# A change to a kernel

A Trainium2 kernel in raw Bass. Each change is traced through the code before it is run; then its result is given, and at the end why.

## The inputs

From the reference program:

~~~python
D_MODEL = 1024
BATCH = 1
SEQ = 512
DEPTH = 2
D_MIX = D_MODEL
GROUP = D_MIX // 4
HEAD_DIM = 64
N_HEADS = GROUP // HEAD_DIM
D_IN = 10 * GROUP
CONV_WIDTH = 31
RET_CHUNK = 128
RET_ROT_THETA = 10000.0
MOBA_BLOCK = 256
MOBA_TOPK = 3
MOBA_QCHUNK = 64
ROPE_THETA = 500000.0
ROT_DIM = HEAD_DIM // 4
POOL_WINDOWS = (2, 4, 8, 16)
POOL_GROUP = GROUP // len(POOL_WINDOWS)
D_FF = -(-8 * D_MODEL // (3 * 256)) * 256
NEG = -1e30
kernel_name = "hybrid_parallel_conv_ret_moba_pool"
_drawn_inputs = setup_inputs
def setup_inputs(seed: int = 0) -> dict:
    key = jax.random.key(seed)
    ks = jax.random.split(key, 24)
    f32 = jnp.float32
    nrm = lambda k, shp, sc: jax.random.normal(k, shp, f32) * sc
    L = DEPTH
    return {
        "x": nrm(ks[0], (BATCH, SEQ, D_MODEL), 1.0),
        "attn_pre_g": 1.0 + nrm(ks[1], (L, D_MODEL), 0.05),
        "w_in": nrm(ks[2], (L, D_MODEL, D_IN), D_MODEL ** -0.5),
        "conv_w": nrm(ks[3], (L, CONV_WIDTH, GROUP), CONV_WIDTH ** -0.5),
        "conv_b": nrm(ks[4], (L, GROUP), 0.02),
        "conv_ln_g": 1.0 + nrm(ks[5], (L, GROUP), 0.05),
        "conv_ln_b": nrm(ks[6], (L, GROUP), 0.02),
        "ret_gn_g": 1.0 + nrm(ks[7], (L, GROUP), 0.05),
        "ret_gn_b": nrm(ks[8], (L, GROUP), 0.02),
        "pool_w": nrm(ks[9], (L, len(POOL_WINDOWS), POOL_GROUP, POOL_GROUP), POOL_GROUP ** -0.5),
        "pool_b": nrm(ks[10], (L, GROUP), 0.02),
        "pool_scale": 1.0 + nrm(ks[11], (L, GROUP), 0.1),
        "w_out": nrm(ks[12], (L, D_MIX, D_MODEL), D_MIX ** -0.5),
        "attn_post_g": 1.0 + nrm(ks[13], (L, D_MODEL), 0.05),
        "ffn_pre_g": 1.0 + nrm(ks[14], (L, D_MODEL), 0.05),
        "w_gate": nrm(ks[15], (L, D_MODEL, D_FF), D_MODEL ** -0.5),
        "w_up": nrm(ks[16], (L, D_MODEL, D_FF), D_MODEL ** -0.5),
        "w_down": nrm(ks[17], (L, D_FF, D_MODEL), D_FF ** -0.5),
        "ffn_post_g": 1.0 + nrm(ks[18], (L, D_MODEL), 0.05),
    }
def setup_inputs(seed=0):
    import zlib
    import numpy as np
    out = dict(_drawn_inputs(seed))
    spreads = {}
    factors = {'conv_ln_b': 4.734, 'ret_gn_b': 5.349, 'pool_b': 2.938}
    for name, (base, spread) in spreads.items():
        noise = np.random.default_rng([zlib.crc32(name.encode()), seed]).standard_normal(out[name].shape)
        drawn = base * np.exp(spread * noise) if base else spread * noise
        out[name] = __import__('jax').numpy.asarray(drawn.astype(out[name].dtype))
    for name, factor in factors.items():
        out[name] = (out[name] * factor).astype(out[name].dtype)
    return out
~~~

## The kernel

This version passes the check below. Parts that the changes do not touch are left out, as marked.

~~~python
import math
from contextlib import ExitStack
import concourse.bass as bass
from concourse import mybir
F32 = mybir.dt.float32
F16 = mybir.dt.float16
BF16 = mybir.dt.bfloat16
I32 = mybir.dt.int32
ALU = mybir.AluOpType
ACT = mybir.ActivationFunctionType
AX_X = mybir.AxisListType.X
P = 128
DM = 1024
S = 512
L = 2
KT = DM // P
HALF = S // 2
NT = S // P
G = DM // 4
HD = 64
NH = G // HD
CW = 31
# ... lines 23 to 25 left out
SLOT = 2048
PARTS = 4
RAW = SLOT // PARTS
NRAW = 8
EARLY = 2 * PARTS
QUADS = 32
W_SCALE = 1024.0
A_SCALE = 32.0
UNSCALE = 1.0 / (W_SCALE * A_SCALE)
# ... lines 35 to 45 left out
SLOTS = DN0 + N_DN
# ... lines 47 to 61 left out
UNIT_AT = {(slot, t): i for i, (slot, tiles) in enumerate(UNITS) for t in tiles}
FIRST_OF = {slot: min(UNIT_AT[slot, t] for t in TILES) for slot in range(SLOTS)}
LAST_OF = {slot: max(UNIT_AT[slot, t] for t in TILES) for slot in range(SLOTS)}
HIDDEN = [(slot - GU0, tiles) for slot, tiles in UNITS if GU0 <= slot < DN0]
HS_AT = ((1, 1), (0, 0), (1, 0), (0, 1))
HS_SUM = (1, 3, 2, 4)
HS_SIGN = (1.0, -1.0, 1.0, 1.0)
HIDDEN_AT = {(f, t): i for i, (f, tiles) in enumerate(HIDDEN) for t in tiles}
PAIR = (0, 2, 6, 4)
assert len(UNIT_AT) == NT * SLOTS
def fast(n):
    return n % SLOTS - GU0 in FAST
QUAD0, BEFORE, holder = [], [], {}
top = 0
for n in range(L * SLOTS):
    if fast(n) and any((top + q) % QUADS == QUADS - 1 for q in (1, 3, 5)):
        top += 1
    places = [(top + q) % QUADS for q in range(7 if fast(n) else 4)]
    QUAD0.append(top)
    BEFORE.append(max([holder[p] for p in places if p in holder], default=-1))
    for p in places:
        holder[p] = n
    top += len(places)
# ... lines 85 to 91 stand in the diff
    for i in range(FIRST_OF[GU0], FIRST_OF[DN0]):
        FREED_BY[l * NU + i] = []
        while n // SLOTS * NU + LAST_OF[BEFORE[n] % SLOTS] <= l * NU + i and BEFORE[n] // SLOTS == n // SLOTS:
            FREED_BY[l * NU + i].append(n)
            n += 1
    REST.append(range(n, min((l + 1) * SLOTS + 4, L * SLOTS)))
TICK0 = []
TICKS = 0
for slot, tiles in UNITS:
    TICK0.append(TICKS)
    TICKS += 2 * KT if slot < OUT0 or GU0 <= slot < DN0 else 4
OUT_TICK = TICK0[FIRST_OF[OUT0]]
GU_TICK = TICK0[FIRST_OF[GU0]]
DN_TICK = TICK0[UNIT_AT[DN0 + N_DN - DN_TAIL, 0]]
AT = [
    {
        ("pre_T", 2): 57, ("pre_T", 3): 58, ("moba_T", 0): 96, ("moba_T", 1): 107, ("moba_stage", 0): 124,
        ("moba_stage", 1): 134, ("moba_T", 2): 150, ("moba_stage", 2): 158, ("moba_stage", 3): 164,
        ("moba_stage", 4): 174, ("moba_stage", 5): 176, ("moba_Y", 0): 179, ("moba_T", 3): 180,
        ("moba_stage", 6): 184, ("conv_T", 0): 186, ("moba_stage", 7): 208, ("ret_T", 0): 211,
        ("conv_Y", 0): 211, ("ret_S", 0): 212, ("ret_O", 0): 217, ("ret_T", 1): 219, ("moba_stage", 8): 221,
        ("ret_S", 1): 225, ("ret_O", 1): 229, ("moba_stage", 9): 258, ("ret_T", 2): 277,
        ("moba_stage", 10): 280, ("ret_S", 2): 280, ("moba_stage", 11): 285, ("moba_Y", 1): 293,
# ... lines 115 to 134 left out
for name, cols in (("cw", 2 * CW), ("cb", 2),
# ... lines 136 to 138 left out
PARX = {}
PARX_COLS = 0
PARX_FROM = (("lng", "lng", 2, 1.0 / RS), ("lng_half", "lng", 2, 0.5 / RS), ("lnb_half", "lnb", 2, 0.5),
             ("gng", "gng", 2, 1.0 / RS), ("pbs", "pb", 2, 1.0))
for name, _, cols, _ in PARX_FROM:
    PARX[name] = PARX_COLS
    PARX_COLS += cols
CST = {}
CST_COLS = 0
for name, cols in (("ident", P), ("tri", P), ("ident16", P // 2),
                   ("neg16", P // 2), ("rqc", NT * NH * 32), ("rqs", NT * NH * 32),
                   ("rkc", NT * NH * 32), ("rks", NT * NH * 32), ("mc", NT * NH * 8), ("ms", NT * NH * 8),
                   ("adj", 2 * 16)):
    CST[name] = CST_COLS
    CST_COLS += cols
def trunk_program(nc, x, weights, params, gains, pool_w, consts, out):
    with ExitStack() as ctx:
        def sb(name, shape, dt=F32):
            return ctx.enter_context(nc.sbuf_tensor(name, shape, dt))
        def sem(name):
            return ctx.enter_context(nc.semaphore(name))
        xs = sb("xs", [P, NT, DM])
        hT = sb("hT", [P, 2, KT, S], F16)
# ... lines 162 to 174 stand in the diff
        par = sb("par", [P, L, PAR_COLS])
        parx = sb("parx", [P, L, PARX_COLS])
        bd = sb("bd", [P, L, 2, P])
        small = sb("small", [P, 172])
        ps = ctx.enter_context(nc.psum_tensor("ps", [P, 8 * 512], F32))
        bank = [ps[:, 512 * i:512 * (i + 1)] for i in range(8)]
        def C(name):
            at = CST[name]
            nxt = min([v for v in CST.values() if v > at] + [CST_COLS])
            return cst[:, at:nxt]
        ident, tri = C("ident"), C("tri")
        ident16, neg16 = C("ident16").bitcast(BF16), C("neg16").bitcast(BF16)
        fT = U[:, :].bitcast(F16).rearrange("p (h f t) -> p h f t", h=2, f=FT)
        def carve(buf, sizes):
            at, got = 0, []
            for n in sizes:
                got.append(buf[:, at:at + n])
                at += n
            return got
        (ycat_w, ubuf_w, rv_w, mv_w, mqk_w, mkT_w, mqT_w, o_w, th_w, state_w) = carve(
            U, [KT * S, 2 * (16 + S), NT * G, NT * G, 2 * 2 * G, 2 * S, 2 * 2 * P, 2 * G, 2 * HALF, 2 * P])
        ycat = ycat_w.bitcast(F16).rearrange("p (h k t) -> p h k t", h=2, k=KT)
        ubuf = ubuf_w.rearrange("p (c t) -> p c t", c=2)
# ... lines 198 to 207 left out
        sm = sm_w.rearrange("p (h t) -> p h t", h=4)
        pr_w, pT_w = gbc[:, 0, :], gbc[:, 1, :]
        pr = pr_w.rearrange("p (b t) -> p b t", b=2)
        pT = pT_w.rearrange("p (b j t) -> p b j t", b=2, j=NT)
        t2_w, t4_w, t8, pooled_w = carve(Z, [2 * (HALF + 14), 2 * (HALF + 12), HALF + 8, 2 * HALF])
        t2 = t2_w.rearrange("p (c t) -> p c t", c=2)
        t4 = t4_w.rearrange("p (c t) -> p c t", c=2)
        pooled = pooled_w.rearrange("p (c t) -> p c t", c=2)
        (rz_w, cn_w, yb_w, m1, m2, hb_w, ca_w, mo_w) = carve(
            E, [2 * HALF, 2 * G, 2 * HALF, 2 * HALF, 2 * HALF, 2 * (CW - 1 + S), 2 * HALF, 2 * G])
        mo = mo_w.rearrange("p (t c) -> p t c", t=2)
        rz = rz_w.rearrange("p (c t) -> p c t", c=2)
        cn = cn_w.rearrange("p (t c) -> p t c", t=2)
        ybuf = yb_w.rearrange("p (c t) -> p c t", c=2)
        hbuf = hb_w.rearrange("p (c t) -> p c t", c=2)
        cacc = ca_w.rearrange("p (c t) -> p c t", c=2)
        state = state_w.rearrange("p (c e) -> p c e", c=2)
        sil = R[:, 0:2 * S].rearrange("p (b t) -> p b t", b=2)
        fbuf = R[:, 2 * S:4 * S].rearrange("p (b t) -> p b t", b=2)
        m_at = 6 * HALF
        xn = [E[:, m_at:m_at + DM], E[:, 4672 - 4 - DM:4672 - 4]]
        h32 = U[:, 6656:6656 + 4 * DM].rearrange("p (i j k t) -> p i j k t", i=2, j=2, k=KT // 2)
# ... lines 230 to 235 stand in the diff
        def half(s):
            return slice(HALF * s, HALF * (s + 1))
        def span(tiles):
            return slice(P * tiles[0], P * (tiles[-1] + 1))
        def tok(t):
            return slice(P * t, P * (t + 1))
        def b256(b):
            return bank[b][:, :].rearrange("p (c t) -> p c t", c=2)
        def b128(b):
            return bank[b][:, :].rearrange("p (c t) -> p c t", c=4)
        def par_col(l, name, c):
            return par[:, l, PAR[name] + c:PAR[name] + c + 1]
        def px(l, name, c):
            return parx[:, l, PARX[name] + c:PARX[name] + c + 1]
        def pair(t):
            return ps[:, 512 * PAIR[t]:512 * (PAIR[t] + 2)]
        ident_in = sem("ident_in")
        gain_in = [sem(f"gain_in{b}") for b in range(2)]
        consts_in = sem("consts_in")
        params_in = sem("params_in")
        maps_in = sem("maps_in")
        x_in = [sem(f"x_in{t}") for t in range(NT)]
        zeros_sb = sem("zeros_sb")
        hi_split = sem("hi_split")
        lo_split = sem("lo_split")
# ... lines 261 to 307 left out
        mq_sb = sem("mq_sb")
        mk_sb = sem("mk_sb")
        mrot = sem("mrot")
        mv_sb = sem("mv_sb")
        mT_ps = sem("mT_ps")
        mkT_sb = sem("mkT_sb")
        mS_ps = sem("mS_ps")
        mM = sem("mM")
        mP = sem("mP")
        mPT_ps = sem("mPT_ps")
        mPT_sb = sem("mPT_sb")
        mPV = sem("mPV")
        mO_sb = sem("mO_sb")
        mY_ps = sem("mY_ps")
        moba_hi = sem("moba_hi")
        moba_y = sem("moba_y")
        sil_done = sem("sil_done")
        f_sb = sem("f_sb")
        f_hi = sem("f_hi")
        f_lo = sem("f_lo")
        dn_half = sem("dn_half")
        h32_in = sem("h32_in")
        h_sum = sem("h_sum")
# ... lines 331 to 336 stand in the diff
        u_sb = sem("u_sb")
        p7_ps = sem("p7_ps")
        v_sb = sem("v_sb")
        c12_ps = sem("c12_ps")
        c22_ps = sem("c22_ps")
        out_ready = sem("out_ready")
        stored = sem("stored")
        raw_in = [sem(f"raw_in{i}") for i in range(NRAW)]
        early_in = [sem(f"early_in{i}") for i in range(EARLY)]
        def unit_no(l, slot, s):
            return l * NU + UNIT_AT[(slot, 2 * s + 1)] + 1
        def tile_no(l, slot, t):
            return l * NU + UNIT_AT[(slot, t)] + 1
        def slot_free(n):
            return l_of(n) * NU + LAST_OF[n % SLOTS] + 1
        def l_of(n):
            return n // SLOTS
        def hs(l, s):
            return 2 * l + s + 1
        def ts(l, t):
            return NT * l + t + 1
        def ths(l, t, h):
            return NH * (NT * l + t) + h + 1
# ... lines 360 to 373 left out
                return two_halves(b), two_halves(b + 2)
            return bank[b][:, :], bank[b + 1][:, :]
        def like_gu(f, buf):
            return buf.rearrange("p (b t) -> p b t", b=2) if f in FAST else buf
        def fast_no(l, f):
            return FAST_NO[l * SLOTS + GU0 + f] + 1
        def quad(n, q, p):
            return ring[:, (QUAD0[n] + q) % QUADS, p, :]
        def quads2(n, q, p):
            at = (QUAD0[n] + q) % QUADS
            return ring[:, at:at + 2, p, :]
        def yno(kind, l, t):
            return NT * (2 * l + (kind == "fpost")) + t
        def xno(kind, l, t):
            return NT * (2 * l + (kind == "fpre")) + t
        def raw_part(i):
            return slice(RAW * i, RAW * (i + 1))
        def raw_home(n):
            if PARTS <= n < PARTS + EARLY:
                e = n - PARTS
                return ycat_w[:, raw_part(e)], early_in[e], 16
            m = n if n < PARTS else n - EARLY
            return raw[:, m % NRAW, :], raw_in[m % NRAW], 16 * (m // NRAW + 1)
# ... lines 397 to 402 stand in the diff
        block = ctx.enter_context(nc.Block())
        @block.sync
        def _(sp):
            def gain_load(g, l):
                sp.dma_start(gbc[:, g % 2, :], gains[l, g, :, :]).then_inc(gain_in[g % 2], 16)
            sp.dma_start(xs[:, 0, :], x[tok(0), :]).then_inc(x_in[0], 16)
            gain_load(1, 0)
            sp.dma_start(ident, consts[:, 0:P]).then_inc(ident_in, 16)
            sp.dma_start(xs[:, 1, :], x[tok(1), :]).then_inc(x_in[1], 16)
            for n in range(PARTS * L * SLOTS):
                l, at = n // (PARTS * SLOTS), n % (PARTS * SLOTS)
                if n == PARTS:
                    sp.dma_start(par[:, :, :], params).then_inc(params_in, 16)
                dst, landed, _ = raw_home(n)
                if n >= NRAW + PARTS + EARLY:
                    sp.wait_ge(lo_split, raw_freed(n - NRAW))
# ... lines 419 to 424 stand in the diff
                if n == 3 * PARTS - 1:
                    sp.dma_start(cst[:, P:], consts[:, P:]).then_inc(consts_in, 16)
                    sp.wait_ge(dve_tick, 1)
                    for i in range(L):
                        for g in range(4):
                            r = slice(HD * (g % 2), HD * (g % 2) + HD)
                            sp.dma_start(bd[r, i, g // 2, r], pool_w[i, g, :, :]).then_inc(maps_in, 16)
                if at == PARTS * (GU0 + 3) - 1:
                    sp.wait_ge(mPT_ps, ths(l, NT - 1, NH - 1))
                    gain_load(0, l)
                    sp.wait_ge(mPV, ths(l, NT - 1, NH - 1))
                    gain_load(3, l)
                if at == PARTS * (GU0 + 20) - 1:
                    sp.wait_ge(x_upd, yno("post", l, NT - 1) + 1)
                    gain_load(2, l)
                    if l + 1 < L:
                        sp.wait_ge(xn_sb, xno("fpre", l, NT - 1) + 1)
                        gain_load(1, l + 1)
            for i in range(2 * NT):
                t, cols = i // 2, slice(512 * (i % 2), 512 * (i % 2 + 1))
                sp.wait_ge(out_ready, i + 1)
                sp.dma_start(out[tok(t), cols], xs[:, t, cols]).then_inc(stored, 16)
            sp.wait_ge(stored, 32 * NT)
        SCALED = L * (len(PARX_FROM) + 1)
        @block.gpsimd
        def _(pool):
            pool.wait_ge(params_in, 16)
            for l in range(L):
                for name, source, cols, scale in PARX_FROM:
                    nc.gpsimd.tensor_scalar(parx[:, l, PARX[name]:PARX[name] + cols],
                                            par[:, l, PAR[source]:PAR[source] + cols], scale, 1.0, ALU.mult,
                                            ALU.mult).then_inc(setup_done, 1)
            for l in range(L):
                cw = par[:, l, PAR["cw"]:PAR["cw"] + 2 * CW]
                nc.gpsimd.tensor_scalar(cw, cw, 0.5 * UNSCALE, 1.0, ALU.mult, ALU.mult).then_inc(setup_done, 1)
            pool.wait_ge(setup_done, SCALED)
            for l in range(L):
# ... lines 462 to 467 stand in the diff
            freed_by = [None] * 8
            def take(b, sem, value):
                if freed_by[b] is not None:
                    pe.wait_ge(*freed_by[b])
                freed_by[b] = (sem, value)
            def split3(dst, w, a, first, last, weights_still, **kw):
                for i, (pw, pa) in enumerate(((0, 0), (0, 1), (1, 0))):
                    st, mv_ = (w[pw], a[pa]) if weights_still else (a[pa], w[pw])
                    ins = mm(dst, st, mv_, start=first and i == 0, stop=last and i == 2, **kw)
                return ins
            def transpose(dst, src):
                return nc.tensor.transpose(dst, src, ident)
            def last_read(l, slot, s):
                if slot >= GU0:
                    return f_sb, fno(l, slot - GU0, 2 * s)
                return {CONV_A: (hb_sb, hs(l, s)), CONV_G: (glu_th, hs(l, s)), RQ: (rot_done, 2 * hs(l, s) - 1),
                        RK: (rot_done, 2 * hs(l, s)), RV: (rv_sb, hs(l, s)), POOL: (pool_u, hs(l, s)),
                        MQ: (mq_sb, hs(l, s)), MK: (mk_sb, hs(l, s)), MV: (mv_sb, hs(l, s)),
                        RG: (ret_g, hs(l, s))}[slot]
            def unit(l, i, between):
                slot, tiles = UNITS[i]
                s, t = tiles[0] // 2, tiles[0]
                between(0)
                by_parts = l == 0 and i == 0
                if FIRST_OF[slot] == i and not by_parts:
                    pe.wait_ge(lo_split, PARTS * (l * SLOTS + slot + 1))
                wide = slot < OUT0 or GU0 <= slot < DN0
                def w(p, k, cols):
# ... lines 496 to 498 left out
                    return quad(n, 2 * k + cols.start // RAW, p)
# ... lines 500 to 502 left out
                if slot < OUT0:
                    b = unit_bank(slot, s)
                    take(b, *last_read(l, slot, s))
                    for c in range(2):
                        for k in range(KT):
# ... lines 508 to 511 left out
                            if by_parts and c == 0 and k % 2 == 0:
                                pe.wait_ge(lo_split, k // 2 + 1)
# ... lines 514 to 520 left out
                elif slot - GU0 in FAST:
                    last = seven_products(l, slot - GU0, lambda part: between(part))
                elif wide:
# ... lines 524 to 535 left out
                else:
# ... lines 537 to 542 left out
                    src = ycat if kind == "post" else fT
                    final = (l, slot, t) == (L - 1, SLOTS - 1, NT - 1)
                    for i, (m, c) in enumerate([(i // 2, i % 2) if final else (i % 2, i // 2) for i in range(4)]):
# ... lines 546 to 551 left out
                        last = split3(bank[PAIR[t] + m][:, :], [w(0, c, cols), w(1, c, cols)],
                                      [src[:, 0, k, tok(t)], src[:, 1, k, tok(t)]], n == 0 and c == 0,
# ... lines 554 to 557 left out
            def seven_products(l, f, between):
# ... lines 559 to 567 left out
                def product(b, q, a, first, last):
                    for k in range(KT // 2):
                        cols = slice(P * k, P * (k + 1))
                        for j, (pw, pa) in enumerate(((0, 0), (0, 1), (1, 0))):
# ... lines 572 to 583 left out
                product(be, Q_X1, hs_(0), True, True)
                between(4)
                pe.wait_ge(p1_copied, i)
                product(bb, Q_X3, hs_(1), False, True).then_inc(p6_ps, 1)
# ... lines 588 to 647 left out
            def to_channels(b, src, done):
                for c in range(2):
                    for t in range(2):
                        last = transpose(b256(b)[:, c, tok(t)], src[:, t, P * c:P * (c + 1)])
# ... lines 652 to 748 left out
            def wake(n):
                for _ in range(n):
# ... lines 751 to 757 left out
            for l in range(L):
                for i in range(NU):
                    unit(l, i, lambda part: small_products(l, TICK0[i] + part))
        @block.scalar
        def _(act):
            A = nc.scalar.activation
            def copy(dst, src, scale=1.0):
                return A(dst, src, ACT.Copy, scale=scale)
            def square_y(kind, l, t):
# ... lines 767 to 772 left out
                A(sink[:, :], pair(t), ACT.Square, scale=UNSCALE * DM ** -0.5,
                  accum_out=ssq[:, t:t + 1]).then_inc(y_sq, 1)
            def square_x(kind, l, t):
# ... lines 776 to 781 left out
                A(pair(t), xs[:, t, :], ACT.Square, scale=DM ** -0.5,
                  accum_out=ssq[:, 4 + t:5 + t]).then_inc(x_sq, 1)
            def h_hi_of(kind, l, t):
# ... lines 785 to 787 left out
                copy(hT[:, 0, :, tok(t)], pair(t).rearrange("p (k t) -> p k t", k=KT),
                     A_SCALE / RN).then_inc(h_hi, 1)
            def hi_of(src, ready, kt, l, s, scale, done):
                act.wait_ge(ready, hs(l, s) * (2 if ready is pool_y32 else 1))
                copy(ycat[:, 0, kt:kt + 2, half(s)], src, scale).then_inc(done, 1)
            th_read, ybuf_read = [], []
            def th_free(reader):
                for sem_, value in th_read:
                    act.wait_ge(sem_, value)
                th_read[:] = [reader]
            def ybuf_free(reader):
                for sem_, value in ybuf_read:
                    act.wait_ge(sem_, value)
# ... lines 801 to 809 left out
            def affine(dst, src, scale, bias):
                return A(dst, src, ACT.Identity, scale=scale, bias=bias)
# ... lines 812 to 844 left out
            def from_unit(l, slot, s, dst, done):
                act.wait_ge(unit_done, unit_no(l, slot, s))
                copy(dst, b256(unit_bank(slot, s)), UNSCALE).then_inc(done, 1)
            def ret_T_copy(l, t):
# ... lines 849 to 851 left out
                copy(rT, b128(4)).then_inc(retT_sb, 1)
            def ret_O_copy(l, t):
# ... lines 854 to 856 left out
                copy(osb[:, t % 2, :], bank[5][:, 0:G]).then_inc(retO_sb, 1)
            def moba_in(l, s, q):
# ... lines 859 to 862 left out
                copy(mqk[:, q, :, :], b256(unit_bank(slot, s)),
                     UNSCALE * (HD ** -0.5 if q == 0 else 1.0)).then_inc(done, 1)
            def m_T_copy(l, t):
# ... lines 866 to 870 left out
                copy(mqT[:, t % 2, :, :], b128(4)[:, 0:2, :]).then_inc(mqT_sb, 1)
                copy(mkT[:, :, tok(t)], b128(4)[:, 2:4, :]).then_inc(mkT_sb, 1)
            def m_exp(l, t, h):
# ... lines 874 to 881 left out
                A(pr[:, h % 2, 0:w], bank[(4, 6)[h % 2]][:, 0:w], ACT.Exp, bias=nms[:, c:c + 1],
                  accum_out=sums[:, c:c + 1]).then_inc(mP, 1)
            def m_PT_copy(l, t, h):
# ... lines 885 to 888 left out
                copy(pT[:, h % 2, 0:t + 1, :], b128(5)[:, 0:t + 1, :]).then_inc(mPT_sb, 1)
# ... lines 890 to 906 left out
            def hidden_hi(l, f, tiles):
                n = fno(l, f, tiles[0])
                act.wait_ge(f_sb, n)
                copy(fT[:, 0, f, span(tiles)], fbuf[:, n % 2, 0:P * len(tiles)]).then_inc(f_hi, 1)
            def h32_copy(l, t):
                act.wait_ge(h_lo, xno("fpre", l, t) + 1)
                copy(h32_by_tile[:, t // 2, :, P * (t % 2):P * (t % 2 + 1)],
                     pair(t).rearrange("p (k t) -> p k t", k=KT), A_SCALE / RN).then_inc(h32_in, 1)
            def hS_hi_of(l, c):
                act.wait_ge(h_sum, 4 * l + HS_SUM[c])
                copy(hS[c][:, 0], h32[:, HS_AT[c][0], HS_AT[c][1]], HS_SIGN[c]).then_inc(hS_hi, 1)
            def p1_copy(l, f):
                i = fast_no(l, f)
                act.wait_ge(p1_ps, i)
                copy(bank[gu_bank(f) + 1][:, 0:HALF], bank[gu_bank(f)][:, 0:HALF]).then_inc(p1_copied, 1)
            def u_copy(l, f):
# ... lines 923 to 926 left out
                copy(u_w, bank[gu_bank(f) + 1][:, 0:HALF]).then_inc(u_sb, 1)
            def v_copy(l, f):
# ... lines 929 to 932 left out
                copy(v_w, bank[gu_bank(f) + 1][:, 0:HALF]).then_inc(v_sb, 1)
# ... lines 934 to 939 left out
            def main_steps(l, i0, i1):
                for i in range(i0, i1):
                    f, _ = HIDDEN[i]
# ... lines 943 to 952 left out
                    split_hi_chunks(new, 3, 4)
                    if f in FAST:
                        v_copy(l, f)
                silu(l, *HIDDEN[i1 - 1])
                split_hi(*FREED_BY[l * NU + FIRST_OF[GU0] + i1 - 1])
                hidden_hi(l, *HIDDEN[i1 - 1])
            def split_hi_chunk(n, part):
                if n >= L * SLOTS:
                    return
                if BEFORE[n] >= 0 and part == 0:
                    act.wait_ge(unit_done, slot_free(BEFORE[n]))
                i = PARTS * n + part
                if not fast(n):
                    src, landed, value = raw_home(i)
                    act.wait_ge(landed, value)
                    copy(quad(n, part, 0), src, W_SCALE).then_inc(hi_split, 1)
                elif part == 0:
                    src, landed, value = raw_home(i)
                    act.wait_ge(landed, value)
                    copy(quad(n, Q_A11, 0), src, W_SCALE).then_inc(hi_split, 1)
                elif part == 1:
                    for j in (1, 2):
                        _, landed, value = raw_home(i + j)
# ... lines 976 to 984 stand in the diff
                        split_hi_chunk(n, part)
            def split_hi_chunks(slots, c0, c1):
                k = PARTS * len(slots)
                for c in range(k * c0 // 4, k * c1 // 4):
                    split_hi_chunk(slots[c // PARTS], c % PARTS)
            square_x("pre", 0, 0)
            square_x("pre", 0, 1)
            split_hi(0)
            h_hi_of("pre", 0, 0)
            h_hi_of("pre", 0, 1)
            split_hi(1, 2)
            act.wait_ge(setup_done, SCALED + L)
            split_hi(3)
            for l in range(L):
                square_x("pre", l, 2)
                square_y("fpost", l - 1, 3)
                square_x("pre", l, 3)
                z = l * SLOTS
                split_hi(z + 4)
                h_hi_of("pre", l, 2)
                moba_in(l, 0, 0)
                h_hi_of("pre", l, 3)
# ... lines 1007 to 1104 left out
            for m in range(2):
# ... lines 1106 to 1108 left out
                A(sink[:, 512 * m:512 * (m + 1)], bank[PAIR[NT - 1] + m][:, :], ACT.Square, scale=UNSCALE * DM ** -0.5,
                  accum_out=ssq[:, NT - 1 + 4 * m:NT + 4 * m]).then_inc(y_sq, 1)
        @block.vector
        def _(dve):
# ... lines 1113 to 1120 left out
            def rsqrt(cols, fill=None):
                xx, tt, yy = rsx[:, cols], rst[:, cols], rsy[:, cols]
                after()
                tick(V.tensor_scalar(yy.bitcast(I32), xx.bitcast(I32), -0.5, RSQRT_MAGIC, ALU.mult, ALU.add))
                for step, c in enumerate((-3.0, -12.0, -768.0)):
                    n = ticks[0]
                    if fill:
                        fill()
                    after(n)
                    if cols.stop - cols.start == 2:
                        for i in (cols.start, cols.start + 1):
                            n = tick(V.tensor_scalar(rst[:, i:i + 1], rsy[:, i:i + 1], rsy[:, i:i + 1],
                                                     rsx[:, i:i + 1], ALU.mult, ALU.mult))
                    else:
                        n = tick(V.tensor_tensor(tt, yy, yy, ALU.mult))
                        if fill:
                            fill()
                        after(n)
                        n = tick(V.tensor_tensor(tt, tt, xx, ALU.mult))
                    if fill:
                        fill()
                    after(n)
                    ins = V.scalar_tensor_tensor(out=yy, in0=tt, scalar=c, in1=yy, op0=ALU.add, op1=ALU.mult)
                    if step < 2:
# ... lines 1145 to 1177 stand in the diff
                elif part == 0:
                    src, at = raw_home(n)[0], [quad(slot, Q_A11, p) for p in range(2)]
# ... lines 1180 to 1186 stand in the diff
            def split_lo(*slots):
                for slot in slots:
                    for part in range(PARTS):
                        split_lo_part(slot, part)
            def split_lo_chunks(slots, c0, c1):
                k = PARTS * len(slots)
                for c in range(k * c0 // 4, k * c1 // 4):
                    split_lo_part(slots[c // PARTS], c % PARTS)
            def h_sums(l):
                dve.wait_ge(h32_in, ts(l, NT - 1))
                i = 4 * l
                V.tensor_tensor(h32[:, 1, 1], h32[:, 1, 1], h32[:, 1, 0], ALU.subtract).then_inc(h_sum, 1)
                dve.wait_ge(h_sum, i + 1)
                V.tensor_tensor(h32[:, 1, 0], h32[:, 0, 0], h32[:, 1, 0], ALU.subtract).then_inc(h_sum, 1)
                dve.wait_ge(h_sum, i + 2)
                V.tensor_tensor(h32[:, 0, 0], h32[:, 0, 0], h32[:, 1, 1], ALU.add).then_inc(h_sum, 1)
                dve.wait_ge(h_sum, i + 3)
                V.tensor_tensor(h32[:, 0, 1], h32[:, 0, 0], h32[:, 0, 1], ALU.subtract).then_inc(h_sum, 1)
            def hS_lo_of(l, c):
                dve.wait_ge(hS_hi, 4 * l + c + 1)
                V.scalar_tensor_tensor(out=hS[c][:, 1], in0=h32[:, HS_AT[c][0], HS_AT[c][1]], scalar=HS_SIGN[c],
                                       in1=hS[c][:, 0], op0=ALU.mult, op1=ALU.subtract).then_inc(hS_lo, 1)
            def c12_add(l, f):
                b = gu_bank(f)
                dve.wait_ge(u_sb, fast_no(l, f))
                V.tensor_tensor(bank[b + 2][:, 0:HALF], bank[b + 3][:, 0:HALF], u_w, ALU.add).then_inc(c12_ps, 1)
            def c22_add(l, f):
                b = gu_bank(f)
                dve.wait_ge(v_sb, fast_no(l, f))
                V.tensor_tensor(bank[b + 3][:, 0:HALF], bank[b + 3][:, 0:HALF], v_w, ALU.add).then_inc(c22_ps, 1)
            def rstd(c, mean_done, other=None):
                v, y, h = nv[:, c:c + 1], ny[:, c:c + 1], nh[:, c % 4:c % 4 + 1]
                dve.wait_ge(*mean_done)
                if other is None:
                    tick(V.tensor_scalar(v, ssq[:, c:c + 1], 1e-6, None, ALU.add))
                else:
                    tick(V.tensor_scalar(v, ssq[:, c:c + 1], ssq[:, other:other + 1], 1e-6, ALU.add, ALU.add))
                after()
                tick(V.tensor_scalar(y.bitcast(I32), v.bitcast(I32), -0.5, RSQRT_MAGIC, ALU.mult, ALU.add))
# ... lines 1226 to 1228 left out
                tick(V.scalar_tensor_tensor(out=h, in0=h, scalar=-10.0 / 3.0, in1=h, op0=ALU.add, op1=ALU.mult))
                after()
                tick(V.scalar_tensor_tensor(out=y, in0=h, scalar=5.0, in1=y, op0=ALU.add, op1=ALU.mult))
# ... lines 1232 to 1234 left out
                tick(V.scalar_tensor_tensor(out=y, in0=h, scalar=-64.0 / 3.0, in1=y, op0=ALU.add, op1=ALU.mult))
                after()
                return y
            def norm_y(kind, l, t):
# ... lines 1239 to 1250 left out
                V.scalar_tensor_tensor(out=xs[:, t, :], in0=pair(t), scalar=UNSCALE / RN, in1=xs[:, t, :],
                                       op0=ALU.mult, op1=ALU.add).then_inc(x_upd, 1)
            def norm_out(t):
# ... lines 1254 to 1258 left out
                for m in range(2):
                    cols = slice(512 * m, 512 * (m + 1))
                    src = bank[PAIR[t] + m][:, :]
                    at = tick(V.scalar_tensor_tensor(out=src, in0=src, scalar=r, in1=gbc[:, 0, cols], op0=ALU.mult,
                                                     op1=ALU.mult))
                    after(at)
                    V.scalar_tensor_tensor(out=xs[:, t, cols], in0=src, scalar=UNSCALE / RN, in1=xs[:, t, cols],
                                           op0=ALU.mult, op1=ALU.add).then_inc(out_ready, 1)
# ... lines 1267 to 1287 left out
            def lo_of(src, ready, kt, l, s, scale, done):
                dve.wait_ge(ready, hs(l, s))
                V.scalar_tensor_tensor(out=ycat[:, 1, kt:kt + 2, half(s)], in0=src, scalar=scale,
                                       in1=ycat[:, 0, kt:kt + 2, half(s)], op0=ALU.mult,
                                       op1=ALU.subtract).then_inc(done, 1)
            def glu(l, s):
                dve.wait_ge(unit_done, unit_no(l, CONV_A, s))
                dve.wait_ge(glu_th, hs(l, s))
                at = CW - 1 + HALF * s
                V.scalar_tensor_tensor(out=hbuf[:, :, at:at + HALF], in0=th, scalar=1.0,
                                       in1=b256(unit_bank(CONV_A, s)), op0=ALU.add,
# ... lines 1299 to 1301 left out
            def conv(l, s, n):
# ... lines 1303 to 1309 left out
                for i in range(taps_done[(l, s)], min(taps_done[(l, s)] + n, 2 * CW)):
                    k, c = i // 2, i % 2
                    src = hbuf[:, c, HALF * s + k:HALF * s + k + HALF]
                    w = par_col(l, "cw", 2 * k + c)
                    if k == 0:
                        ins = V.tensor_scalar(cacc[:, c, :], src, w, par_col(l, "cb", c), ALU.mult, ALU.add)
                    else:
                        after(tap_tick[c])
                        ins = V.scalar_tensor_tensor(out=cacc[:, c, :], in0=src, scalar=w,
                                                     in1=cacc[:, c, :], op0=ALU.mult, op1=ALU.add)
                    if i == 2 * CW - 1:
# ... lines 1321 to 1327 left out
            def conv_norm(l, s, fill=None):
# ... lines 1329 to 1336 left out
                tick(V.tensor_scalar(rsx[:, 8:10], cmv.rearrange("p (t v) -> p t v", v=2)[:, :, 1], 1e-5, None,
                                     ALU.add))
# ... lines 1339 to 1345 left out
            def conv_out(l, s):
                dve.wait_ge(conv_th, 2 * hs(l, s))
                dve.wait_ge(conv_z, 2 * hs(l, s))
                V.scalar_tensor_tensor(out=ybuf, in0=th, scalar=1.0, in1=ybuf, op0=ALU.add,
                                       op1=ALU.mult).then_inc(conv_y32, 1)
            scratch_read = []
            def rotate(out_, u, cos, sin, n, w):
                ma = m1[:, 0:2 * n * w].rearrange("p (a h d) -> p a h d", a=n, h=2)
                mb = m2[:, 0:2 * n * w].rearrange("p (a h d) -> p a h d", a=n, h=2)
                for sem_, value in scratch_read:
                    dve.wait_ge(sem_, value)
# ... lines 1357 to 1361 left out
                return V.tensor_tensor(out_, ma, mb, ALU.add)
# ... lines 1363 to 1398 left out
            def ret_state(l, t):
# ... lines 1400 to 1404 left out
                for i in range(2):
                    r = slice(HD * i, HD * i + HD)
                    ins = V.tensor_tensor(state[r, :, r], state[r, :, r], b128(6)[r, 0:2, r], ALU.add)
# ... lines 1408 to 1411 left out
            def ret_norm(l, s, fill=None):
# ... lines 1413 to 1421 left out
                tick(V.tensor_scalar(rsx[:, 0:8], mvr.rearrange("p (i v) -> p i v", v=2)[:, :, 1], 1e-5, None,
                                     ALU.add))
# ... lines 1424 to 1430 left out
            def gate(l, s):
# ... lines 1432 to 1434 left out
                V.scalar_tensor_tensor(out=gt, in0=th, scalar=1.0, in1=b256(unit_bank(RG, s)), op0=ALU.add,
# ... lines 1436 to 1440 left out
            def pool_windows(l, s):
# ... lines 1442 to 1447 left out
                tick(V.tensor_tensor(t2, ubuf[:, :, at - 14:at + HALF], ubuf[:, :, at - 15:at + HALF - 1],
                                     ALU.add))
                after()
                tick(V.tensor_tensor(t4, t2[:, :, 2:], t2[:, :, 0:HALF + 12], ALU.add))
                after()
                tick(V.tensor_tensor(t8, t4[:, 1, 4:], t4[:, 1, 0:HALF + 8], ALU.add))
# ... lines 1454 to 1456 left out
                tick(V.tensor_tensor(w16[hi_, :], t8[hi_, 8:], t8[hi_, 0:HALF], ALU.add))
# ... lines 1458 to 1464 left out
                for i, (r, c, v) in enumerate(sums_):
# ... lines 1466 to 1479 left out
            def m_norm(l, t):
# ... lines 1481 to 1483 left out
                tick(V.reciprocal(rinv[:, c:c + NH], sums[:, c:c + NH]))
# ... lines 1485 to 1513 left out
            def main_steps(l, i0, i1):
                for i in range(i0, i1):
                    f, _ = HIDDEN[i]
# ... lines 1517 to 1538 left out
            tick(V.memset(hbuf[:, :, 0:CW - 1], 0.0))
# ... lines 1540 to 1543 left out
            for part in range(1, PARTS):
                split_lo_part(0, part)
# ... lines 1546 to 1549 left out
            for l in range(L):
# ... lines 1551 to 1589 left out
                conv(l, 0, 2 * CW)
# ... lines 1591 to 1640 left out
                conv(l, 1, 2 * CW)
# ... lines 1642 to 1690 left out
def constants():
# ... lines 1692 to 1716 left out
    for g, w in enumerate(WINDOWS):
# ... lines 1718 to 1721 left out
def kernel(x, attn_pre_g, w_in, conv_w, conv_b, conv_ln_g, conv_ln_b, ret_gn_g, ret_gn_b, pool_w, pool_b,
           pool_scale, w_out, attn_post_g, ffn_pre_g, w_gate, w_up, w_down, ffn_post_g):
    import numpy as np
    import concourse.bacc as bacc
    from concourse.bass_utils import run_bass_kernel_spmd
    w_in, w_out, w_gate, w_up, w_down = map(np.asarray, (w_in, w_out, w_gate, w_up, w_down))
    weights = np.empty((L, SLOTS, P, SLOT), np.float32)
    by_col = w_in.reshape(L, KT, P, N_IN, G)
    for slot, blk in BLOCK_OF.items():
        weights[:, slot] = by_col[:, :, :, blk].transpose(0, 2, 1, 3).reshape(L, P, SLOT)
    out_k = [k + c for k in (4, 0, 2, 6) for c in range(2)]
    weights[:, OUT0:GU0] = w_out.reshape(L, KT, P, DM)[:, out_k].reshape(L, N_OUT, 2, P, DM).transpose(
        0, 1, 3, 2, 4).reshape(L, N_OUT, P, SLOT)
    gu = np.stack([w_gate.reshape(L, KT, P, FT, P), w_up.reshape(L, KT, P, FT, P)], axis=4)
    weights[:, GU0:DN0] = gu.transpose(0, 3, 2, 1, 4, 5).reshape(L, N_GU, P, SLOT)
    weights[:, DN0:] = w_down.reshape(L, N_DN, 2, P, DM).transpose(0, 1, 3, 2, 4).reshape(L, N_DN, P, SLOT)
    for f in FAST:
        by_k = weights[:, GU0 + f].reshape(L, P, 2, KT // 2, 2, P)
        quads = np.stack([by_k[:, :, 0, :, 0], by_k[:, :, 0, :, 1], by_k[:, :, 1, :, 1], by_k[:, :, 1, :, 0]], axis=2)
        weights[:, GU0 + f] = quads.reshape(L, P, SLOT)
    weights = np.ascontiguousarray(weights.reshape(L * SLOTS, P, PARTS, RAW).transpose(0, 2, 1, 3)).reshape(
        L * SLOTS * PARTS, P, RAW)
    params = np.empty((P, L, PAR_COLS), np.float32)
    gains = np.empty((L, 4, P, DM), np.float32)
    for g, a in enumerate((attn_post_g, attn_pre_g, ffn_post_g, ffn_pre_g)):
        gains[:, g] = np.asarray(a)[:, None, :]
    for name, a in (("cw", conv_w), ("cb", conv_b), ("lng", conv_ln_g), ("lnb", conv_ln_b),
                    ("gng", ret_gn_g), ("gnb", ret_gn_b), ("pb", pool_b), ("ps", pool_scale)):
        a = np.asarray(a).reshape(L, -1, P)
        params[:, :, PAR[name]:PAR[name] + a.shape[1]] = a.transpose(2, 0, 1)
# ... lines 1752 to 1758 stand in the diff
    trunk_program(nc, *aps, out)
    got = run_bass_kernel_spmd(nc, [{f"{n}_dram": a for n, a in arrays.items()}], core_ids=[0])
    return got.results[0]["out_dram"].reshape(1, S, DM)
~~~

## The check

Each version is built for the chip and then run in the instruction-level simulator with its race detector on. The run must end, and the outputs must be finite and agree with the reference within bounds. A version can fail by a data race, a semaphore race, a deadlock, NaN or inf, wrong values, a read of memory that it has not written, or a refusal by the build. The simulator fills memory that was never written with NaN and refuses most reads of bytes that still belong to an earlier tile. The race detector takes semaphore waits and drains, with what follows from them, as order. Queue order serves between TensorE's matmuls and transposes, except in the row-tile case below; on another engine it does not order a compute instruction's write after an earlier compute instruction's read, whatever the distance. It also counts as data races, when nothing orders them, two engines on one PSUM bank and 32-partition quadrant, reads included; two matmuls from different row tiles of one tiling mode into one bank and quadrant; and two Pool instructions in which different Q7 cores both read or both write the same 16 partitions, the cores being counted from each operand's start partition. A wait on an engine's compute instruction covers its earlier compute instructions. Most reads of SBUF or PSUM bytes last written under another tensor's name are refused, padding included.

## Change 1, to the kernel above

~~~diff
--- before.py
+++ after.py
@@ -85,7 +85,7 @@
 FAST_SLOTS = [n for n in range(L * SLOTS) if fast(n)]
 FAST_NO = {n: i for i, n in enumerate(FAST_SLOTS)}
 Q_A11, Q_B22, Q_B21, Q_X1, Q_X2, Q_X3, Q_X4 = range(7)
-FREES = ((0, 1, 2, 3), (0, 0, 1, 1))
+FREES = ((0, 1, 2, 3), (0, 2, 1, 1))
 FREED_BY, REST = {}, []
 for l in range(L):
     n = l * SLOTS + GU0 + 6
@@ -162,13 +162,11 @@
         R = sb("R", [P, 2048])
         Z = sb("Z", [P, 2 * (HALF + 14) + 2 * (HALF + 12) + HALF + 8 + 2 * HALF])
         gbc = sb("gbc", [P, 2, DM])
-        sink = sb("sink", [P, DM], BF16)
         gt_w = sb("gt", [P, 2 * HALF])
         gt = gt_w[:, :].rearrange("p (c t) -> p c t", c=2)
         zeros = gt_w[:, :].bitcast(F16)
-        raw = sb("raw", [P, NRAW, RAW])
+        raw = sb("raw", [P, NRAW + 4, RAW])
         ring = sb("ring", [P, QUADS, 2, RAW], F16)
-        xsum = sb("xsum", [P, 4, RAW])
         U = sb("U", [P, FT * S])
         E = sb("E", [P, 4672])
         cst = sb("cst", [P, CST_COLS])
@@ -230,6 +228,7 @@
         h32_by_tile = U[:, 6656:6656 + 4 * DM].rearrange("p (i k t) -> p i k t", i=2, k=KT)
         hS = [w.bitcast(F16).rearrange("p (h k t) -> p h k t", h=2, k=KT // 2)
               for w in (E[:, 0:DM], xn[0], xn[1], Z[:, 0:DM])]
+        sink = hb_w[:, CW - 1:CW - 1 + DM // 2].bitcast(BF16)
         u_w, v_w = gt_w[:, 0:HALF], gt_w[:, HALF:2 * HALF]
         (rsx, rst, rsy, nmr, nms, sums, rinv, bst, mvr, cst_st, cmv, ssq, nv, ny, nh) = carve(
             small, [10, 10, 10, 10, 8, 8, 8, 48, 16, 12, 4, 8, 8, 8, 4])
@@ -331,6 +330,8 @@
         hS_hi = sem("hS_hi")
         hS_lo = sem("hS_lo")
         x_sum = sem("x_sum")
+        x2_in = [sem(f"x2_in{i}") for i in range(2)]
+        x12_sum = sem("x12_sum")
         p1_ps = sem("p1_ps")
         p1_copied = sem("p1_copied")
         p6_ps = sem("p6_ps")
@@ -397,6 +398,12 @@
         def raw_pair(n):
             at = (n - EARLY) % NRAW
             return raw[:, at:at + 2, :]
+        def x12_home(n):
+            a = (PARTS * n - EARLY) % NRAW // PARTS
+            return PARTS * a + 1, NRAW + a
+        def x12_pair(n):
+            x1, x2 = x12_home(n)
+            return raw[:, x1:x2 + 1:x2 - x1, :]
         def raw_freed(n):
             slot, part = n // PARTS, n % PARTS
             return PARTS * slot + FREES[fast(slot)][part] + 1
@@ -419,6 +426,11 @@
                 elif n >= NRAW + EARLY:
                     sp.wait_ge(lo_split, raw_freed(n - NRAW - EARLY))
                 sp.dma_start(dst, weights[n, :, :]).then_inc(landed, 16)
+                if n % PARTS == 1 and fast(n // PARTS):
+                    i = FAST_NO[n // PARTS]
+                    if i >= 2:
+                        sp.wait_ge(lo_split, PARTS * FAST_SLOTS[i - 2] + 3)
+                    sp.dma_start(raw[:, x12_home(n // PARTS)[1], :], weights[n, :, :]).then_inc(x2_in[i % 2], 16)
                 if n == 2 * PARTS - 1:
                     for t in range(2, NT):
                         sp.dma_start(xs[:, t, :], x[tok(t), :]).then_inc(x_in[t], 16)
@@ -462,6 +474,14 @@
                 pbs = parx[:, l, PARX["pbs"]:PARX["pbs"] + 2]
                 nc.gpsimd.tensor_tensor(pbs, pbs, par[:, l, PAR["ps"]:PAR["ps"] + 2],
                                         ALU.mult).then_inc(setup_done, 1)
+            for i, n in enumerate(FAST_SLOTS):
+                x1, x2 = x12_home(n)
+                _, landed, value = raw_home(PARTS * n + 1)
+                pool.wait_ge(landed, value)
+                nc.gpsimd.dma_start(raw[:, x1, :], weights[PARTS * n, :, :], accum_op=ALU.add).then_inc(x12_sum, 16)
+                pool.wait_ge(x2_in[i % 2], 16 * (i // 2 + 1))
+                nc.gpsimd.dma_start(raw[:, x2, :], weights[PARTS * n + 2, :, :],
+                                    accum_op=ALU.add).then_inc(x12_sum, 16)
         @block.tensor
         def _(pe):
             mm = nc.tensor.matmul
@@ -976,9 +996,12 @@
                         act.wait_ge(landed, value)
                     copy(quads2(n, Q_B22, 0), raw_pair(i + 1), W_SCALE).then_inc(hi_split, 1)
                 else:
-                    act.wait_ge(x_sum, 3 * FAST_NO[n] + (1 if part == 2 else 3))
-                    copy(quads2(n, Q_X1 if part == 2 else Q_X3, 0), xsum[:, 2 * part - 4:2 * part - 2, :],
-                         W_SCALE).then_inc(hi_split, 1)
+                    if part == 2:
+                        act.wait_ge(x12_sum, 32 * (FAST_NO[n] + 1))
+                    else:
+                        act.wait_ge(x_sum, 2 * FAST_NO[n] + 2)
+                    copy(quads2(n, Q_X1 if part == 2 else Q_X3, 0),
+                         x12_pair(n) if part == 2 else raw[:, NRAW + 2:NRAW + 4, :], W_SCALE).then_inc(hi_split, 1)
             def split_hi(*slots):
                 for n in slots:
                     for part in range(PARTS):
@@ -1145,33 +1168,27 @@
                         tick(ins)
                 return ins
             def weight_sums(n, step):
-                base, i = PARTS * n, 3 * FAST_NO[n]
+                base, i = PARTS * n, FAST_NO[n]
                 r = (base - EARLY) % NRAW
-                if i and step < 2:
-                    dve.wait_ge(lo_split, PARTS * FAST_SLOTS[i // 3 - 1] + 3 + step)
+                _, landed, value = raw_home(base + 2 + step)
+                dve.wait_ge(landed, value)
                 if step == 0:
-                    for part in range(3):
-                        _, landed, value = raw_home(base + part)
-                        dve.wait_ge(landed, value)
-                    V.tensor_tensor(xsum[:, 0:2, :], raw[:, r:r + 2, :], raw[:, r + 1:r + 3, :],
+                    if i:
+                        dve.wait_ge(lo_split, PARTS * FAST_SLOTS[i - 1] + 4)
+                    dve.wait_ge(x12_sum, 32 * (i + 1))
+                    V.tensor_tensor(raw[:, NRAW + 2, :], raw[:, r + 1, :], raw[:, r + 2, :], ALU.add).then_inc(x_sum, 1)
+                else:
+                    dve.wait_ge(x_sum, 2 * i + 1)
+                    V.tensor_tensor(raw[:, NRAW + 3, :], raw[:, NRAW + 2, :], raw[:, r + 3, :],
                                     ALU.add).then_inc(x_sum, 1)
-                elif step == 1:
-                    dve.wait_ge(x_sum, i + 1)
-                    V.tensor_tensor(xsum[:, 2, :], xsum[:, 0, :], raw[:, r + 2, :], ALU.add).then_inc(x_sum, 1)
-                else:
-                    _, landed, value = raw_home(base + 3)
-                    dve.wait_ge(landed, value)
-                    dve.wait_ge(x_sum, i + 2)
-                    V.tensor_tensor(xsum[:, 3, :], xsum[:, 2, :], raw[:, r + 3, :], ALU.add).then_inc(x_sum, 1)
             def split_lo_part(slot, part):
                 if slot >= L * SLOTS:
                     return
                 n = PARTS * slot + part
-                if fast(slot) and part == 0:
+                if fast(slot) and part == 1:
                     weight_sums(slot, 0)
+                if fast(slot) and part == 2:
                     weight_sums(slot, 1)
-                if fast(slot) and part == 1:
-                    weight_sums(slot, 2)
                 dve.wait_ge(hi_split, n + 1)
                 if not fast(slot):
                     src, at = raw_home(n)[0], [quad(slot, part, p) for p in range(2)]
@@ -1180,7 +1197,7 @@
                 elif part == 1:
                     src, at = raw_pair(n + 1), [quads2(slot, Q_B22, p) for p in range(2)]
                 else:
-                    src = xsum[:, 2 * part - 4:2 * part - 2, :]
+                    src = x12_pair(slot) if part == 2 else raw[:, NRAW + 2:NRAW + 4, :]
                     at = [quads2(slot, Q_X1 if part == 2 else Q_X3, p) for p in range(2)]
                 V.scalar_tensor_tensor(out=at[1], in0=src, scalar=W_SCALE, in1=at[0], op0=ALU.mult,
                                        op1=ALU.subtract).then_inc(lo_split, 1)
@@ -1752,7 +1769,7 @@
     arrays = {"x": np.ascontiguousarray(np.asarray(x).reshape(S, DM)),
               "weights": weights, "params": params, "gains": gains,
               "pool_w": np.ascontiguousarray(pool_w), "consts": constants()}
-    nc = bacc.Bacc("TRN2", target_bir_lowering=False, num_devices=1, dynamic_dma_scratch_size=256)
+    nc = bacc.Bacc("TRN2", target_bir_lowering=False, num_devices=1, dynamic_dma_scratch_size=2048)
     aps = [nc.dram_tensor(f"{n}_dram", a.shape, mybir.dt.from_np(a.dtype), kind="ExternalInput").ap()
            for n, a in arrays.items()]
     out = nc.dram_tensor("out_dram", (S, DM), F32, kind="ExternalOutput").ap()
~~~

### Trace

1. The hunks, in order.
 - `FREES` fast row becomes (0, 2, 1, 1): raw part 1 is freed by lo part 2.
 - `sink` and `xsum` go; `raw` grows from 8 to 12 rows.
 - `sink` becomes a bf16 view of `hb_w` in `E`.
 - New semaphores are `x2_in[2]` and `x12_sum`; new helpers are `x12_home` and `x12_pair`.
 - SP loads part 1 a second time into row 8 or 9.
 - Pool issues two accumulating DMAs per fast slot, both on `x12_sum`.
 - ACT waits and sources for parts 2 and 3 change.
 - `weight_sums` has two steps, before parts 1 and 2.
 - The lo source changes, and the DMA scratch goes from 256 to 2048.

2. Values and indices. For a fast slot n, r = (4n-8)%8 is 0 or 4, so a = n%2. `x12_home` gives rows (1, 8) or (5, 9). `raw[:, x1:x2 + 1:x2 - x1, :]` is 1:9:7, rows 1 and 8, or 5:10:4, rows 5 and 9. Row x1 becomes w1+w0 and row x2 becomes w1+w2. Row 10 is (w0+w1)+w2 and row 11 adds w3. The four sums equal those of `xsum`, so the values agree.

3. Space per partition. `sink` gives back 2048 bytes and `xsum` 8192; `raw` takes 8192 and scratch, if counted per partition, 1792 more. The net is 256 bytes less. An accumulating DMA must be SWDGE, and `nc.gpsimd.dma_start` is; the dtype is F32 on both sides, so no cast occurs.

4. Could `sink` overwrite live `E` bytes? `hb_w` starts at 5*512 = 2560 and has 1084 columns, to 3644. `sink` covers 2590 to 3102, which is channel 0 columns 30 to 541. The zeros of channel 0 (0 to 29) and channel 1 (542 to 571) stay intact. `xn[0]` ends at 2560 and `xn[1]` starts at 3644. `square_y("fpost", l - 1, 3)` writes `sink` in layer l before `glu`; `dve.wait_ge(glu_th, hs(l, s))` waits on a later ACT instruction, which covers the earlier square. Each `glu` rewrites the columns that `conv` reads. The post squares come on ACT after `conv_scale(l, 1)`, whose wait on `conv_rs` covers Vector's taps of both halves.

5. Is row r+3 reloaded under step 1's read? `FREES` frees part 3 at lo part 1, but step 1 now reads r+3 after that, before lo part 2. The SP queue loads part 1 of slot n+2 first, and that load waits for `lo_split` 4n+3, which is lo part 2. A wait on that covers the earlier DVE add, so part 3 of n+2 is safe. Row r+0 is read only by part 0, matching its 0.

6. Is row 8+a reloaded too early? The explicit wait names `FAST_SLOTS[i - 2]`, which need not share the row. The previous user of the row has the same parity, hence is slot n-2 or earlier; the part 1 wait just before asks for 4(n-2)+3 if n-2 is fast, 4(n-2)+2 if not, beyond any earlier slot. That closes it for any set `FAST`.

7. `x2_in[i % 2]`: load i+2 waits for lo part 2 of fast slot i, which follows `x12_sum`, which follows Pool's wait for load i. Only one increment set is in flight per semaphore.

8. Rows 10 and 11: step 0 waits for `PARTS * FAST_SLOTS[i - 1] + 4`, the previous lo part 3, which followed its hi part. `x_sum` reaches 2i+1 and 2i+2, matching ACT's `2 * FAST_NO[n] + 2`. For i = 0 the waits are 1 and 2. Order is complete.

9. Deadlock? Pool for i needs SP's part 1 and second load. SP for slot n needs lo part 2 of n-2, which needs Pool's work for n-2. DVE step 0 needs part 2 of its own slot, loaded after the same wait. Everything points backwards, so no cycle shows.

10. `x12_sum` carries all slots. Pool's loop is: wait landed, DMA, wait `x2_in`, DMA, next i. It never waits on `x12_sum`. Are the DMAs of i+1 held until those of i have been counted?
 Take adjacent fast slots n and n+1 as i and i+1. Part 1 of n+1 is loaded after `lo_split` 4(n-1)+3; its second load waits for `FAST_SLOTS[i - 1]`, part 2. Neither depends on slot n's part 2. So with i = 0, Pool can have DMAs 0 and 1 of slot n and then 2 and 3 of slot n+1 in flight.

11. Readers of i = 0 wait for `x12_sum` 32. Each DMA posts +1 from each of 16 engines as each finishes. Engines 0 to 14 may finish all of DMAs 0, 1 and 2 while engine 15 has finished none: the count is 45, past 32, with shares of rows x1 and x2 of slot n not yet accumulated. The Trainium skill's page on DMA gives this case: two DMAs in flight that share one semaphore let the wait for the earlier pass on the later one's completions, and one queue does not order completion. A middle trip, i = 5 waiting for 192 with i = 6 in flight, behaves the same.

12. Does adjacency hold? The lines defining `FAST` are left out. With a gap of two or more, SP's part 1 wait for the later slot covers lo part 2 of the earlier slot, and the hazard vanishes. The two alternating rows, `x2_in[i % 2]`, the `i - 2` wait and the old wait on `FAST_SLOTS[i - 1]` all make sense for neighbouring fast slots, so adjacency is likely.

13. Weighing. Data values, space, `sink` and the row reuse all close. What stays open is `x12_sum`: increments of slot n+1 can meet the wait meant for slot n. Its consequence would also be an unordered read of `raw`, but the wait itself is the first thing wrong. The forecast is a semaphore race, with remaining doubt over the unseen `FAST`.

Verdict before the run: it fails with a semaphore race (chance of passing: 22 in 100).

### Result

The version failed with a semaphore race.

~~~text
SemaphoreRace: Pool (I-925) increments semaphore 188:x12_sum from 32 to 48 and is not ordered after Activation (I-10242)'s wait for it >= 32, which can be met by Pool (I-921) (incremented it to 16), Pool (I-923) (incremented it to 32) and also by Pool (I-923) (incremented it to 32) and this update: on hardware the wait may pass after either.
~~~

## Trying a fix

Steps 10 and 11 found this. Pool I-921 and I-923 are slot n's DMAs, raising `x12_sum` to 32; I-925 is DMA 2, raising it to 48; Activation I-10242 waits for 32. A repair must complete slot n's DMAs before Pool issues the next pair.

~~~diff
--- before.py
+++ after.py
@@ -478,4 +478,6 @@
                 x1, x2 = x12_home(n)
                 _, landed, value = raw_home(PARTS * n + 1)
+                if i:
+                    pool.wait_ge(x12_sum, 32 * i)
                 pool.wait_ge(landed, value)
                 nc.gpsimd.dma_start(raw[:, x1, :], weights[PARTS * n, :, :], accum_op=ALU.add).then_inc(x12_sum, 16)
~~~

Before pair i, Pool waits for 32 * i, the full count of all earlier pairs. Later increments are then ordered after those that the waits of Activation and Vector counted, which makes them safe. The awaited DMAs are already issued and complete by themselves, so no cycle is added, and no space or semaphore is used. `x2_in` and the rows looked closed in the trace; a hidden fault in unseen lines is the remaining risk. Chance of passing: 80 in 100.

The patched version passed the check.

The run passed, though not on a chip: with `pool.wait_ge(x12_sum, 32 * i)`, pair i's increments follow those that earlier readers counted. The patch cures the fault. It gives up the overlap of neighbouring pairs' accumulating DMAs. The sentence before the patch, "A repair must complete slot n's DMAs before Pool issues the next pair" is too strong: semaphores alternating by `i % 2`, as `x2_in` has, could serve.

## Why change 1 failed

For a wait for at least a count, an increment that the wait did not count is safe when ordered after the wait, or after the increments that the wait counted. Here the increments of Pool's next pair were ordered after neither. Before the change, Vector made the sums itself and raised `x_sum` from its own instructions, with a wait between the steps, so no DMA completion fed that count. A run on the chip could give wrong values: the Trainium skill's DMA page records stale reads from a semaphore shared this way, and here ACT could copy rows lacking their added weights.

The trace in hindsight. The forecast of a semaphore race was right. Steps 10 and 11 decided it, and 15 × 3 = 45 is correct.

Step 10 misstates its own trip i = 0. "Part 1 of n+1 is loaded after `lo_split` 4(n-1)+3" holds only where n-1 is fast; before the first fast slot it is 4(n-1)+2. "its second load waits for `FAST_SLOTS[i - 1]`" is false there too, since fast index 1 fails `if i >= 2` and has no such wait. The conclusion stands.

Step 12 guessed adjacency, and step 11's pair 5 and 6 leans on it, because `FAST` is left out. The message settles the doubt for the reported pair, since a gap of two or more would order it. The patched version's wait does not depend on the gap.

To carry over. When successive DMAs signal one running semaphore, check that the issuer cannot start the next slot's DMA before the earlier count has been reached in full or every wait on it has passed. If it can, make the issuer wait for the earlier count or for the earlier readers, or give each in-flight slot its own semaphore and trace what orders that semaphore's next increment.
